# A change to a kernel

A Trainium2 kernel in Tile. Each change is traced through the code before it is run; then its result is given, and at the end why.

## The inputs

From the reference program:

~~~python
D_MODEL = 2048
BATCH = 1
SEQ = 256
DEPTH = 1
D_CONV = D_MODEL // 2
CONV_GROUPS = 16
CONV_WIDTH = 3
D_ATTN = D_MODEL - D_CONV
N_HEADS = 8
HEAD_DIM = D_ATTN // N_HEADS
D_MIX = D_CONV + D_ATTN
D_IN = 4 * D_CONV + 4 * D_ATTN
MOBA_BLOCK = 256
MOBA_TOPK = 3
Q_CHUNK = 64
EPS = 1e-6
CTX_LEN = 256
GRID_W = 64
HEAD_DIM_2 = 64
N_Q_HEADS = D_MODEL // (2 * HEAD_DIM_2)
N_KV_HEADS = N_Q_HEADS // 4
ATTN_WIDTH = N_Q_HEADS * HEAD_DIM_2
KV_WIDTH = N_KV_HEADS * HEAD_DIM_2
POOL_WINDOWS = (2, 4, 8, 16)
POOL_GROUPS = len(POOL_WINDOWS)
POOL_WIDTH = D_MODEL - ATTN_WIDTH
POOL_GROUP_DIM = POOL_WIDTH // POOL_GROUPS
MIX_WIDTH = ATTN_WIDTH + POOL_WIDTH
IN_WIDTH = ATTN_WIDTH + 2 * KV_WIDTH + POOL_WIDTH
D_FF = 4 * D_MODEL
WINDOW = 128
BLOCK = 128
ROPE_BASE = 10000.0
N_MOD = 6
NEG_INF = -1e30
_drawn_inputs = setup_inputs
def setup_inputs(seed=0):
    out = dict(first_inputs(seed))
    for name, value in second_inputs(seed + 1).items():
        if name != "x":
            out[name + "_2"] = value
    return out
def setup_inputs(seed=0):
    import zlib
    import numpy as np
    out = dict(_drawn_inputs(seed))
    spreads = {}
    factors = {'ctx_2': 4.045,
     'norm_attn_w_2': 8.0,
     'norm_mlp_w_2': 7.36,
     'attn_sink_2': 8.0,
     'pool_scale_2': 3.065,
     'final_norm_w_2': 2.915}
    for name, (base, spread) in spreads.items():
        noise = np.random.default_rng([zlib.crc32(name.encode()), seed]).standard_normal(out[name].shape)
        drawn = base * np.exp(spread * noise) if base else spread * noise
        out[name] = __import__('jax').numpy.asarray(drawn.astype(out[name].dtype))
    for name, factor in factors.items():
        out[name] = (out[name] * factor).astype(out[name].dtype)
    return out
~~~

## The kernel

This version passes the check below. Parts that the changes do not touch are left out, as marked.

~~~python
from contextlib import ExitStack
import numpy as np
import concourse.bass as bass
import concourse.tile as tile
from concourse import mybir
from concourse._compat import with_exitstack
F32 = mybir.dt.float32
F32R = mybir.dt.float32r
AF = mybir.ActivationFunctionType
OP = mybir.AluOpType
AX = mybir.AxisListType
PSUM = bass.MemoryType.PSUM
P = 128
S = 256
D = 2048
KT = D // P
DFF = 4 * D
EPS = 1e-6
NEG = -1e30
C_ID, C_TRI, C_ANTI = 0, 128, 256
# ... lines 21 to 32 left out
):
    nc = tc.nc
    mm = nc.tensor.matmul
    x, w_in, w_out = x[0], w_in[0], w_out[0]
# ... lines 37 to 47 stand in the diff
    masks = cp.tile([P, 3 * P], F32R, name="masks")
    ident_r, tri_r, anti_r = masks[:, 0:P], masks[:, P:2 * P], masks[:, 2 * P:]
    ones = cp.tile([P, P], F32, name="ones")
# ... lines 51 to 93 stand in the diff
        nc.vector.tensor_scalar(v, ss, 1.0 / n, EPS, op0=OP.mult, op1=OP.add)
        nc.scalar.activation(s, v, AF.Sqrt)
        nc.vector.reciprocal(s, s)
        t = pool.tile([P, width], F32, tag=tag + "t", name="rt")
        nc.vector.tensor_tensor(t, s, s, op=OP.mult)
        nc.vector.scalar_tensor_tensor(t, t, -0.5, v, op0=OP.mult, op1=OP.mult)
        nc.vector.scalar_tensor_tensor(dst, t, 1.5, s, op0=OP.add, op1=OP.mult)
    def nat_rstd(xt):
# ... lines 102 to 110 stand in the diff
        rstd(r, s2, D, 2, sp, "n")
        return r
    def row_bcast(dst, r):
        ps = aux("rb")
        for t in range(2):
            rb = st.tile([P, 512], F32, tag="junk", name="rbc", bufs=1)[:, 0:P]
            nc.vector.tensor_scalar(rb, ones, r[:, t:t + 1], None, op0=OP.mult)
            mm(ps[:, t * P:(t + 1) * P], rb, ident, start=True, stop=True)
        nc.scalar.copy(dst, ps[:, 0:S])
# ... lines 120 to 126 stand in the diff
                                           op0=OP.mult, op1=OP.mult)
            if sh is not None:
                nc.scalar.activation(act[:, 0, j], t[:, j], AF.Identity, bias=sh[:, k:k + 1])
# ... lines 130 to 140 stand in the diff
            L = st.tile([P, 2, 512], F32R, tag="wL", name="wL", bufs=3)
            split(H, L, raw[:, 2 * i:2 * i + 2])
            halves.append((H, L))
        return halves
    def t_group(ps, halves, act, first, last):
        for k in range(4):
            H, L = halves[k // 2]
            kk = k % 2
            ah, al = act[:, 0, k], act[:, 1, k]
# ... lines 150 to 157 left out
    def n_group(ps, halves, act, first, last):
        for k in range(4):
            H, L = halves[k // 2]
            kk = k % 2
            for t in range(2):
                ah, al = act[:, 0, k, t * P:(t + 1) * P], act[:, 1, k, t * P:(t + 1) * P]
# ... lines 164 to 215 stand in the diff
            ps = aux("tin")
            for j in range(2):
                for t in range(2):
# ... lines 219 to 248 stand in the diff
        sqa = p1.tile([P, S], F32, name="sqa")
        sqc = p1.tile([P, 2 * S], F32, name="sqc")
        def unit(kind, w, c0, acts, name, rate, rows=None):
            ps = psm.tile([P, 2, 512], F32, tag="main", name=name)
            n = len(acts)
# ... lines 254 to 262 stand in the diff
                for hh in range(4):
                    junk = st.tile([P, 512], F32, tag="junk", name="junk", bufs=1)
                    nc.scalar.activation(junk[:, 0:P], ps[:, t, hh * P:(hh + 1) * P], AF.Square,
                                         accum_out=ss[:, 4 * t + hh:4 * t + hh + 1])
            r = sp.tile([P, 8], F32, tag="qr", name="qr")
            rstd(r, ss, P, 8, sp, "q")
            qn = p1.tile([P, 2, 512], F32, tag="w4", name="qn", bufs=4)
# ... lines 270 to 274 left out
            qT = p1.tile([P, 4, S], F32, tag="w4", name=name, bufs=4)
# ... lines 276 to 285 left out
        def attn1(hd, qT, kT, v, hh):
            sc = aux("sc1")
            q0, q1 = qT[:, hh, 0:P], qT[:, hh, P:S]
            mm(sc[:, 0:P], q0, kT[:, hh, 0:P], start=True, stop=False, skip_group_check=True)
            mm(sc[:, 0:P], ident_r, tri_r, start=False, stop=False, skip_group_check=True)
            mm(sc[:, P:3 * P], q1, kT[:, hh, :], start=False, stop=False, skip_group_check=True)
            mm(sc[:, 2 * P:3 * P], ident_r, tri_r, start=False, stop=True, skip_group_check=True)
            mx = sp.tile([P, 2], F32, tag="mx", name="mx")
            nc.vector.reduce_max(mx[:, 0:1], sc[:, 0:P], axis=AX.X)
            nc.vector.reduce_max(mx[:, 1:2], sc[:, P:3 * P], axis=AX.X)
            nm = sp.tile([P, 2], F32, tag="nm", name="nm")
            nc.vector.tensor_scalar(nm, mx, -SC1, None, op0=OP.mult)
            pr = p1.tile([P, 3 * P], F32, tag="pr", name="pr", bufs=2)
            sm = sp.tile([P, 2], F32, tag="sm", name="sm")
            nc.scalar.activation(pr[:, 0:P], sc[:, 0:P], AF.Exp, bias=nm[:, 0:1], scale=SC1, accum_out=sm[:, 0:1])
            nc.scalar.activation(pr[:, P:3 * P], sc[:, P:3 * P], AF.Exp, bias=nm[:, 1:2], scale=SC1, accum_out=sm[:, 1:2])
# ... lines 302 to 312 stand in the diff
            nc.scalar.copy(yaT[:, hd], o[:, 0:S])
            if hd == 0:
                nc.scalar.activation(sqa, o[:, 0:S], AF.Square)
            else:
                sq = p1.tile([P, S], F32, tag="sqt", name="sqt")
                nc.scalar.activation(sq, o[:, 0:S], AF.Square)
                nc.vector.tensor_tensor(sqa, sqa, sq, op=OP.add)
        def mix_act(act, yT, gain_off, rBn, f0, sz):
            t = st.tile([P, 4, S], F32, tag="hs", name="hs", bufs=1)
            for j in range(4):
                nc.vector.scalar_tensor_tensor(t[:, j], yT[:, f0 + j], vt[:, gain_off + f0 + j:gain_off + f0 + j + 1],
                                               rBn, op0=OP.mult, op1=OP.mult)
            nc.vector.tensor_tensor(t, t, sz, op=OP.mult)
# ... lines 326 to 331 stand in the diff
            ps = unit(n_group, w_in, 6144 + 512 * half, h, "v_ps", RATE1)
            v = p1.tile([P, 2, 512], F32, tag="w4", name="v", bufs=4)
# ... lines 334 to 340 stand in the diff
            hc = p1.tile([P, 4, S], F32, tag="w4", name="hc", bufs=4)
            for i in range(2):
                nc.scalar.copy(hc[:, 2 * i:2 * i + 2], ps[:, i].rearrange("p (j s) -> p j s", j=2))
# ... lines 344 to 355 left out
            for i in range(2):
# ... lines 357 to 359 left out
                if half == 0 and i == 0:
                    nc.scalar.activation(sqc, y, AF.Square)
                else:
# ... lines 363 to 372 stand in the diff
                ps = unit(t_group, w_in, c0 + 512 * half, h, "z_ps", RATE1)
                sz = p1.tile([P, 4, S], F32, tag="w4", name="sz", bufs=4)
                for i in range(2):
                    nc.scalar.activation(sz[:, 2 * i:2 * i + 2], ps[:, i].rearrange("p (j s) -> p j s", j=2), AF.Silu)
# ... lines 377 to 404 stand in the diff
            for j in range(2):
                k = 2 * kp + j
                jj = k % 4
                t = p2.tile([P, S], F32, tag="ct", name="ct")
                nc.vector.scalar_tensor_tensor(t, ps[:, j], A_C[:, k:k + 1], rBx, op0=OP.mult, op1=OP.mult)
                nc.scalar.activation(a[:, 0, jj], t, AF.Identity, bias=SH_C[:, k:k + 1])
# ... lines 411 to 424 stand in the diff
        def pair_T(src, pr):
            ps = aux("pairT")
            for t in range(2):
# ... lines 428 to 430 left out
        LO, HI = slice(0, 64), slice(64, P)
        SIDES = ((LO, HI), (HI, LO))
        def rope(dst, ps, t, nh):
            src = ps.rearrange("p (h d) -> p h d", d=64)
            cos = rope_t[:, 0, t].unsqueeze(1).to_broadcast([P, nh, 64])
            m2 = p3.tile([P, 8, 64], F32, tag="t2", name="m2")
# ... lines 437 to 451 left out
        def kv_evac(ps, off, roped):
            kd = p3.tile([P, 2, 8, 64], F32, tag="w4", name="kd")
# ... lines 454 to 459 left out
            cs = slice(off * S, off * S + S)
            for pr in range(2):
                pk = pair_T(kd, pr)
                for i, (own, other) in enumerate(SIDES):
                    g = 2 * pr + i
                    for side in (own, other):
                        nc.scalar.copy(KH[side, g, cs], pk[own])
                        nc.vector.tensor_tensor(KL[side, g, cs], pk[own], KH[own, g, cs].bitcast(F32),
                                                op=OP.subtract)
        ps = unit(n_group, w_in2, 1024, hc_acts, "ckv", RATE3)
# ... lines 470 to 475 stand in the diff
            for t in range(2):
# ... lines 477 to 526 stand in the diff
                ps = unit(n_group, w_in2, 1536 + 512 * half, h2, "u2", RATE3)
                band = pp.tile([P, 2, 2, BW], F32, tag="band", name="band")
                nc.sync.dma_start(band, cst[:, C_BAND0:C_COS].rearrange("p (a g w) -> p a g w", a=2, g=4)[
                    :, :, 2 * half:2 * half + 2])
                pw = pp.tile([P, 2, 2, S], F32, tag="pw", name="pw")
                for gg in range(2):
                    nc.sync.dma_start(pw[:, gg], pool_w_2[0, 2 * half + gg].rearrange("(k p) d -> p k d", p=P))
                u = p3.tile([P, 2, 512], F32, tag="w4", name="u2s")
# ... lines 535 to 538 left out
                for gg in range(2):
                    g = 2 * half + gg
                    pl = aux("pool")
                    for ct in range(2):
# ... lines 543 to 545 left out
                        mm(pl[:, ct * S + S - BW:ct * S + S], u[:, 1, cs], band[:, 1, gg], start=False, stop=ct == 1,
                           skip_group_check=True)
                    pls = p3.tile([P, 2, S], F32, tag="t2", name="pls")
# ... lines 549 to 554 left out
                    for dt in range(2):
                        k = 2 * gg + dt
                        sc_ = vt[:, V_PS + 4 * half + k:V_PS + 4 * half + k + 1]
                        o = pm[:, dt * S:dt * S + S]
# ... lines 559 to 568 stand in the diff
                        xT[:, f], ps[:, j // 2, (j % 2) * S:(j % 2 + 1) * S], G_A[:, f:f + 1], xT[:, f],
                        op0=OP.mult, op1=OP.add)
# ... lines 571 to 584 stand in the diff
        with tc.tile_pool(name="pu", bufs=1) as pu:
            hm = []
            for g in range(4):
                a = pu.tile([P, 2, 4, S], F32R, name=f"hm{g}")
# ... lines 589 to 650 stand in the diff
    c[:, C_ID:C_ID + P] = np.eye(P, dtype=np.float32)
    c[:, C_TRI:C_TRI + P] = np.where(i[None, :] <= i[:, None], 0.0, NEG)
    c[:, C_ANTI:C_ANTI + P] = np.where(i[None, :] >= i[:, None], 0.0, NEG)
# ... lines 654 to 672 left out
_CST = _constants()
# ... lines 674 to 677 left out
def kernel(**inputs):
# ... lines 679 to 682 left out
    for name in _INS:
        a = np.ascontiguousarray(inputs[name])
        arrays[f"in_{name}_dram"] = a
        args.append(nc.dram_tensor(f"in_{name}_dram", a.shape, mybir.dt.from_np(a.dtype), kind="ExternalInput").ap())
    arrays["cst_dram"] = _CST
    args.append(nc.dram_tensor("cst_dram", _CST.shape, F32, kind="ExternalInput").ap())
    args.append(nc.dram_tensor("out_0_dram", (1, S, D), F32, kind="ExternalOutput").ap())
# ... lines 690 to 693 left out
~~~

## The check

Each version is built for the chip and then run in the instruction-level simulator with its race detector on. The run must end, and the outputs must be finite and agree with the reference within bounds. A version can fail by a data race, a semaphore race, a deadlock, NaN or inf, wrong values, a read of memory that it has not written, or a refusal by the build. The simulator fills memory that was never written with NaN and refuses most reads of bytes that still belong to an earlier tile. Tile gives a tile its slot at its first write; tiles of one tag take their slots in the order in which the code first writes them, while other ready work may be reordered; a deadlock over slots is found when the kernel is built.

## Change 1, to the kernel above

~~~diff
--- before.py
+++ after.py
@@ -37,11 +37,12 @@
     ctx_in, w_ada, w_in2, w_out2 = ctx_2[0], w_ada_2[0], w_in_2[0], w_out_2[0]
     w_up, w_down, out = w_mlp_up_2[0], w_mlp_down_2[0], out[0]
     cp = ctx.enter_context(tc.tile_pool(name="cp", bufs=1))
-    sp = ctx.enter_context(tc.tile_pool(name="small", bufs=4))
+    sp = ctx.enter_context(tc.tile_pool(name="small", bufs=3))
     st = ctx.enter_context(tc.tile_pool(name="stream", bufs=4))
     rp = ctx.enter_context(tc.tile_pool(name="resid", bufs=1))
     psm = ctx.enter_context(tc.tile_pool(name="psm", bufs=2, space=PSUM))
-    psx = ctx.enter_context(tc.tile_pool(name="psx", bufs=4, space=PSUM))
+    psx = ctx.enter_context(tc.tile_pool(name="psx", bufs=3, space=PSUM))
+    psa = ctx.enter_context(tc.tile_pool(name="psa", bufs=1, space=PSUM))
     def aux(name):
         return psx.tile([P, 512], F32, tag="aux", name=name)
     ident = cp.tile([P, P], F32, name="ident")
@@ -51,43 +52,45 @@
     vt = cp.tile([P, P], F32, name="vt")
     vt2 = cp.tile([P, 98], F32, name="vt2")
     silc = cp.tile([P, 32], F32, name="silc")
+    sil32 = cp.tile([P, KT, 32], F32, name="sil32")
     nsink = cp.tile([P, 16], F32, name="nsink")
     psink = cp.tile([P, 16], F32, name="psink")
     eps_t = cp.tile([P, 1], F32, name="eps_t")
     mod = cp.tile([P, 8, KT], F32, name="mod")
     xnat = [st.tile([P, D], F32, tag="raw", name=f"xnat{t}") for t in range(2)]
+    warm = cp.tile([P, 1], F32, name="warm")
+    nc.vector.memset(eps_t, EPS)
+    nc.scalar.activation(warm, eps_t, AF.Sqrt)
+    ini_cm = tc.tile_pool(name="ini", bufs=1, side="right")
+    ini = ini_cm.__enter__()
+    c0 = ini.tile([P, 3 * P], F32, name="c0")
+    v1 = ini.tile([P, P], F32, name="v1")
+    v2 = ini.tile([P, P], F32, name="v2")
+    nc.sync.dma_start(c0, cst[:, C_ID:C_ID + 3 * P])
     for t in range(2):
-        nc.sync.dma_start(xnat[t], x[t * P:(t + 1) * P, :])
-    with tc.tile_pool(name="ini", bufs=1) as ini:
-        c0 = ini.tile([P, 3 * P], F32, name="c0")
-        nc.sync.dma_start(c0, cst[:, C_ID:C_ID + 3 * P])
-        v1 = ini.tile([P, P], F32, name="v1")
-        v2 = ini.tile([P, P], F32, name="v2")
-        r = 0
-        for a, n in ((norm_gain, 16), (conv_out_gain, 8), (attn_out_gain, 8),
-                     (conv_w, 24), (norm_attn_w_2, 16), (norm_mlp_w_2, 16),
-                     (pool_scale_2, 8), (c_2, 16)):
-            flat = a[0].rearrange("a (n p) -> (a n) p", p=P) if len(a.shape) == 3 \
-                else a[0].rearrange("(n p) -> n p", p=P)
-            nc.sync.dma_start(v1[r:r + n, :], flat)
-            r += n
-        nc.sync.dma_start(v1[112:128, :], c_ctx_2.rearrange("(n p) -> n p", p=P))
-        nc.sync.dma_start(v2[0:96, :], b_ada_2[0].rearrange("(n p) -> n p", p=P))
-        nc.sync.dma_start(v2[96:97, :], q_norm_gain)
-        nc.sync.dma_start(v2[97:98, :], k_norm_gain)
-        nc.sync.dma_start(psink, attn_sink_2.to_broadcast([P, 16]))
-        nc.vector.memset(ones, 1.0)
-        nc.vector.memset(eps_t, EPS)
-        nc.vector.tensor_copy(ident, c0[:, 0:P])
-        nc.vector.tensor_copy(masks, c0)
-        nc.vector.tensor_scalar(nsink, psink, -1.0, None, op0=OP.mult)
-        pv = aux("pv")
-        nc.tensor.transpose(pv[:, 0:P], v1, ident)
-        nc.tensor.transpose(pv[:, P:P + 98], v2[0:98, :], ident[0:98, 0:98])
-        nc.vector.tensor_copy(vt, pv[:, 0:P])
-        nc.vector.tensor_copy(vt2, pv[:, P:P + 98])
+        for hf in range(2):
+            cs = slice(1024 * hf, 1024 * hf + 1024)
+            nc.sync.dma_start(xnat[t][:, cs], x[t * P:(t + 1) * P, cs])
+    v0 = ini.tile([KT, P], F32, name="v0")
+    ng = cp.tile([P, KT], F32, name="ng")
+    nc.sync.dma_start(v0, norm_gain[0].rearrange("(n p) -> n p", p=P))
+    raw0 = st.tile([P, 4, 512], F32, tag="raw", name="raw0")
+    nc.sync.dma_start(raw0, w_in[0:512, 5120:5632].rearrange("(k p) c -> p k c", p=P))
+    pre = [raw0]
+    nc.vector.memset(v1[0:16], 0.0)
+    r = 16
+    for a, n in ((conv_out_gain, 8), (attn_out_gain, 8),
+                 (conv_w, 24), (norm_attn_w_2, 16), (norm_mlp_w_2, 16),
+                 (pool_scale_2, 8), (c_2, 16)):
+        flat = a[0].rearrange("a (n p) -> (a n) p", p=P) if len(a.shape) == 3 \
+            else a[0].rearrange("(n p) -> n p", p=P)
+        nc.sync.dma_start(v1[r:r + n, :], flat)
+        r += n
+    nc.sync.dma_start(v1[112:128, :], c_ctx_2.rearrange("(n p) -> n p", p=P))
+    nc.vector.memset(ones, 1.0)
+    nc.vector.tensor_copy(ident, c0[:, 0:P])
+    nc.vector.tensor_copy(masks, c0)
     V_NG, V_CG, V_AG, V_CW, V_NA, V_NM, V_PS, V_C = 0, 16, 24, 32, 56, 72, 88, 96
-    nc.scalar.activation(silc, vt[:, V_C:V_C + 32], AF.Silu)
     def rstd(dst, ss, n, width, pool, tag):
         v = pool.tile([P, width], F32, tag=tag + "v", name="rv")
         s = pool.tile([P, width], F32, tag=tag + "s", name="rs")
@@ -102,9 +105,13 @@
         ss = sp.tile([P, 2, 4], F32, tag="nss", name="nss")
         for t in range(2):
             for j in range(4):
-                junk = st.tile([P, 512], F32, tag="junk", name="junk", bufs=1)
-                nc.scalar.activation(junk, xt[t][:, j * 512:(j + 1) * 512], AF.Square,
-                                     accum_out=ss[:, t, j:j + 1])
+                xs, o = xt[t][:, j * 512:(j + 1) * 512], ss[:, t, j:j + 1]
+                if j % 2 == 0:
+                    junk = st.tile([P, 512], F32, tag="junk", name="junk", bufs=1)
+                    nc.scalar.activation(junk, xs, AF.Square, accum_out=o)
+                else:
+                    junk = st.tile([P, 1024], F32, tag="hs", name="junk", bufs=1)[:, 0:512]
+                    nc.vector.scalar_tensor_tensor(junk, xs, 1.0, xs, op0=OP.mult, op1=OP.mult, accum_out=o)
         s2 = sp.tile([P, 2], F32, tag="ns2", name="ns2")
         nc.vector.reduce_sum(s2, ss, axis=AX.X)
         r = sp.tile([P, 2], F32, tag="nr", name="nr")
@@ -120,7 +127,7 @@
     def split(H, L, src):
         nc.scalar.copy(H, src)
         nc.vector.tensor_tensor(L, src, H.bitcast(F32), op=OP.subtract)
-    def hsplit(act, src, a, rB, sh, kts):
+    def hsplit(act, src, a, rB, sh, kts, fine=False):
         t = st.tile([P, 4, S], F32, tag="hs", name="hs", bufs=1)
         for j, k in enumerate(kts):
             nc.vector.scalar_tensor_tensor(t[:, j], src[:, j], a[:, k:k + 1], rB,
@@ -130,11 +137,16 @@
                 nc.vector.scalar_tensor_tensor(act[:, 1, j], t[:, j], sh[:, k:k + 1],
                                                act[:, 0, j].bitcast(F32),
                                                op0=OP.add, op1=OP.subtract)
-        if sh is None:
+            elif fine:
+                split(act[:, 0, j], act[:, 1, j], t[:, j])
+        if sh is None and not fine:
             split(act[:, 0], act[:, 1], t)
     def wgroup(w, r0, c0):
-        raw = st.tile([P, 4, 512], F32, tag="raw", name="raw")
-        nc.sync.dma_start(raw, w[r0:r0 + 512, c0:c0 + 512].rearrange("(k p) c -> p k c", p=P))
+        if pre:
+            raw = pre.pop()
+        else:
+            raw = st.tile([P, 4, 512], F32, tag="raw", name="raw")
+            nc.sync.dma_start(raw, w[r0:r0 + 512, c0:c0 + 512].rearrange("(k p) c -> p k c", p=P))
         halves = []
         for i in range(2):
             H = st.tile([P, 2, 512], F32R, tag="wH", name="wH", bufs=3)
@@ -164,52 +176,70 @@
                 mm(ps[:, t], ah, H[:, kk], start=first and k == 0, stop=False)
                 mm(ps[:, t], ah, L[:, kk], start=False, stop=False)
                 mm(ps[:, t], al, H[:, kk], start=False, stop=last and k == 3)
-    ada_q = []
-    def ada_prepare(pools):
-        def gen():
-            for ch, both in ((0, True), (1, True), (2, False), (3, False), (4, False), (5, False)):
-                acc = [pools[i].tile([P, D], F32, tag=f"acc{i}", name=f"acc{i}") for i in range(2 if both else 1)]
-                for k in range(KT):
-                    w = st.tile([P, D], F32, tag="raw", name="wada")
-                    nc.sync.dma_start(w, w_ada[k * P:(k + 1) * P, ch * D:(ch + 1) * D])
-                    for i, a in enumerate(acc):
-                        s = silc[:, 16 * i + k:16 * i + k + 1]
-                        if k == 0:
-                            nc.vector.tensor_scalar(a, w, s, None, op0=OP.mult)
-                        else:
-                            nc.vector.scalar_tensor_tensor(a, w, s, a, op0=OP.mult, op1=OP.add)
-                    if k < KT - 1:
-                        yield
-                for i, a in enumerate(acc):
-                    ada_finish(ch, i, a)
-                yield
-        return gen()
-    def ada_finish(ch, who, acc):
-        ps = aux("adas")
-        for j in range(4):
-            mm(ps[32 * j:32 * j + 32, :], ones[:, 0:32], acc[:, j * 512:(j + 1) * 512],
-               start=True, stop=True)
-        sb = st.tile([P, 512], F32, tag="adasb", name="adasb", bufs=1)
-        nc.scalar.copy(sb, ps)
-        pt = aux("adat")
-        for b in range(4):
-            nc.tensor.transpose(pt[:, b * P:(b + 1) * P], sb[:, b * P:(b + 1) * P], ident)
-        slot = {(0, 0): 0, (1, 0): 1, (0, 1): 2, (1, 1): 3, (2, 0): 4, (3, 0): 5, (4, 0): 6, (5, 0): 7}[(ch, who)]
-        m = mod[:, slot]
-        nc.vector.tensor_tensor(
-            m.rearrange("p (j b) -> p b j", j=4),
-            pt.rearrange("p (b j r) -> p b j r", b=4, j=4)[:, :, :, 0],
-            vt2[:, ch * KT:(ch + 1) * KT].rearrange("p (j b) -> p b j", j=4), op=OP.add)
-        if ch in (1, 4):
-            g = V_NA if ch == 1 else V_NM
-            nc.vector.scalar_tensor_tensor(m, m, 1.0, vt[:, g:g + KT], op0=OP.add, op1=OP.mult)
-    SH_A, A_A, SH_C, A_C, G_A, SH_M, A_M, G_M = [mod[:, i] for i in range(8)]
-    ada_budget = [0.0]
-    def ada_tick(gen, rate):
-        ada_budget[0] += rate
-        while ada_budget[0] >= 1.0:
-            ada_budget[0] -= 1.0
-            next(gen, None)
+    def ada_gen(pool, chunks, on_pe):
+        for ch in chunks:
+            if on_pe:
+                ps = psa.tile([P, 512], F32, tag="ada", name="adaps")
+            else:
+                acc = pool.tile([P, D], F32, tag="acc", name="acc")
+            for k in range(KT):
+                w = st.tile([P, D], F32, tag="raw", name="wada")
+                nc.sync.dma_start(w, w_ada[k * P:(k + 1) * P, ch * D:(ch + 1) * D])
+                if on_pe:
+                    for j in range(4):
+                        mm(ps[32 * j:32 * j + 32, :], sil32[:, k], w[:, j * 512:(j + 1) * 512],
+                           start=k == 0, stop=k == KT - 1)
+                elif k == 0:
+                    nc.vector.tensor_scalar(acc, w, silc[:, 0:1], None, op0=OP.mult)
+                else:
+                    nc.vector.scalar_tensor_tensor(acc, w, silc[:, k:k + 1], acc, op0=OP.mult, op1=OP.add)
+                if k < KT - 1:
+                    yield
+            if not on_pe:
+                ps = aux("adas")
+                for j in range(4):
+                    mm(ps[32 * j:32 * j + 32, :], ones[:, 0:32], acc[:, j * 512:(j + 1) * 512],
+                       start=True, stop=True)
+            sb = st.tile([P, 512], F32, tag="adasb", name="adasb", bufs=1)
+            nc.scalar.copy(sb, ps)
+            pt = psa.tile([P, 512], F32, tag="ada", name="adat") if on_pe else aux("adat")
+            for b in range(4):
+                nc.tensor.transpose(pt[:, b * P:(b + 1) * P], sb[:, b * P:(b + 1) * P], ident)
+            for who in range(2 if on_pe else 1):
+                m = mod[:, ch + 6 * who]
+                nc.vector.tensor_tensor(
+                    m.rearrange("p (j b) -> p b j", j=4),
+                    pt.rearrange("p (b j r) -> p b j r", b=4, j=4)[:, :, :, who],
+                    vt2[:, ch * KT:(ch + 1) * KT].rearrange("p (j b) -> p b j", j=4), op=OP.add)
+                if ch in (1, 4):
+                    g = V_NA if ch == 1 else V_NM
+                    nc.vector.scalar_tensor_tensor(m, m, 1.0, vt[:, g:g + KT], op0=OP.add, op1=OP.mult)
+            yield
+    SH_A, A_A, G_A, SH_M, A_M, G_M, SH_C, A_C = [mod[:, i] for i in range(8)]
+    ada_budget, ada_done = {"pe": 0.0, "dve": 0.0}, {"pe": 0, "dve": 0}
+    tasks, active = [], []
+    def tick(rate):
+        for g in list(active):
+            if next(g, "end") == "end":
+                active.remove(g)
+        if tasks:
+            g = tasks.pop(0)
+            if next(g, "end") != "end":
+                active.append(g)
+        for e, rt in zip(("pe", "dve"), rate):
+            ada_budget[e] += rt
+            while ada_budget[e] >= 1.0:
+                ada_budget[e] -= 1.0
+                ada_step(e)
+    def ada_step(e):
+        if next(ada[e], "end") != "end":
+            ada_done[e] += 1
+    def ada_until(e, steps):
+        while ada_done[e] < steps:
+            ada_step(e)
+    def flush():
+        while tasks or active:
+            tick((0, 0))
     xT = rp.tile([P, KT, S], F32, name="xT")
     def transpose_in(src, tts, dst_fn):
         for kp in range(KT // 2):
@@ -219,30 +249,60 @@
                     nc.tensor.transpose(ps[:, j * S + t * P:j * S + (t + 1) * P],
                                         src[t][:, (2 * kp + j) * P:(2 * kp + j + 1) * P], ident)
             dst_fn(kp, ps.rearrange("p (j s) -> p j s", j=2))
-    def sq_rstdB(sq_acc, rB, n):
-        m = sq_acc.shape[1] // S
+    def sq_rstdB(sqs, rB, n):
+        sl = [q[:, i * S:(i + 1) * S] for q in sqs for i in range(q.shape[1] // S)]
         ps = aux("ssb")
-        for i in range(m):
-            mm(ps[:, 0:S], ones, sq_acc[:, i * S:(i + 1) * S], start=i == 0, stop=i == m - 1)
+        for i, q in enumerate(sl):
+            mm(ps[:, 0:S], ones, q, start=i == 0, stop=i == len(sl) - 1)
         rstd(rB, ps[:, 0:S], n, S, st1, "b")
     st1 = ctx.enter_context(tc.tile_pool(name="st1", bufs=1))
-    acc1_cm = tc.tile_pool(name="acc1", bufs=1, side="right")
-    ada = ada_prepare([rp, acc1_cm.__enter__()])
+    ada = {"pe": ada_gen(rp, (0, 1), True), "dve": ada_gen(rp, (2, 3, 4, 5), False)}
     act_cm = tc.tile_pool(name="act", bufs=6)
     ap_ = act_cm.__enter__()
     def new_act(name):
         return ap_.tile([P, 2, 4, S], F32R, tag="act", name=name)
+    def square_sum(pool, tpool, xs, n, i, sqs):
+        if n == 0 and i == 0:
+            sqs.append(pool.tile([P, 2 * S], F32, name="sq0"))
+            nc.scalar.activation(sqs[0], xs, AF.Square)
+        elif n == 3:
+            sqs.append(pool.tile([P, 2 * S], F32, name=f"sql{i}"))
+            nc.scalar.activation(sqs[-1], xs, AF.Square)
+        else:
+            sq = tpool.tile([P, 2 * S], F32, tag="t2", name="sq")
+            nc.scalar.activation(sq, xs, AF.Square)
+            nc.vector.tensor_tensor(sqs[0], sqs[0], sq, op=OP.add)
+    def put_x(kp, ps):
+        (nc.scalar.copy if kp % 2 else nc.vector.tensor_copy)(xT[:, 2 * kp:2 * kp + 2], ps)
     r0 = nat_rstd(xnat)
+    transpose_in(xnat, 2, put_x)
+    pv = aux("pv")
+    nc.tensor.transpose(pv[:, 0:KT], v0, ident[0:KT, 0:KT])
+    nc.vector.tensor_copy(ng, pv[:, 0:KT])
     rB = st1.tile([P, S], F32, tag="rB", name="rB0")
     row_bcast(rB, r0)
-    def put_x(kp, ps):
-        nc.scalar.copy(xT[:, 2 * kp:2 * kp + 2], ps)
-    transpose_in(xnat, 2, put_x)
     h = []
     for g in range(4):
         a = new_act(f"h{g}")
-        hsplit(a, xT[:, 4 * g:4 * g + 4], vt[:, V_NG:V_NG + KT], rB, None, range(4 * g, 4 * g + 4))
+        hsplit(a, xT[:, 4 * g:4 * g + 4], ng, rB, None, range(4 * g, 4 * g + 4), g == 0)
         h.append(a)
+    def late_vectors():
+        nc.sync.dma_start(v2[0:96, :], b_ada_2[0].rearrange("(n p) -> n p", p=P))
+        nc.sync.dma_start(v2[96:97, :], q_norm_gain)
+        nc.sync.dma_start(v2[97:98, :], k_norm_gain)
+        nc.sync.dma_start(psink, attn_sink_2.to_broadcast([P, 16]))
+        nc.vector.tensor_scalar(nsink, psink, -1.0, None, op0=OP.mult)
+        pv = aux("pv2")
+        nc.tensor.transpose(pv[:, 0:98], v2[0:98, :], ident[0:98, 0:98])
+        nc.vector.tensor_copy(vt2, pv[:, 0:98])
+        nc.tensor.transpose(pv[:, P:2 * P], v1, ident)
+        nc.vector.tensor_copy(vt, pv[:, P:2 * P])
+        nc.scalar.activation(silc, vt[:, V_C:V_C + 32], AF.Silu)
+        nc.vector.memset(sil32, 0.0)
+        for i in range(2):
+            nc.vector.tensor_copy(sil32[:, :, i], silc[:, 16 * i:16 * i + 16])
+        yield
+    tasks.append(late_vectors())
     with tc.tile_pool(name="p1", bufs=1) as p1:
         yaT = p1.tile([P, 8, S], F32, name="yaT")
         ycT = p1.tile([P, 8, S], F32, name="ycT")
@@ -254,9 +314,9 @@
             for g in range(n):
                 halves = wgroup(w, (rows[g] if rows else g) * 512, c0)
                 kind(ps, halves, acts[g], g == 0, g == n - 1)
-                ada_tick(ada, rate)
+                tick(rate)
             return ps
-        RATE1 = 0.56
+        RATE1 = (0.55, 0.3)
         def qk_evac(ps, gain_col, name):
             ss = sp.tile([P, 8], F32, tag="qss", name="qss")
             for t in range(2):
@@ -302,11 +362,13 @@
             nc.vector.reciprocal(sm, sm)
             nc.vector.tensor_scalar(pr[:, 0:P], pr[:, 0:P], sm[:, 0:1], None, op0=OP.mult)
             nc.vector.tensor_scalar(pr[:, P:3 * P], pr[:, P:3 * P], sm[:, 1:2], None, op0=OP.mult)
+            yield
             pt = aux("pt1")
             for b in range(3):
                 nc.tensor.transpose(pt[:, b * P:(b + 1) * P], pr[:, b * P:(b + 1) * P], ident)
             pT = p1.tile([P, 3 * P], F32, tag="pT", name="pT", bufs=2)
             nc.vector.tensor_copy(pT, pt[:, 0:3 * P])
+            yield
             o = aux("o1")
             mm(o[:, 0:S], v[:, 0, hh * P:(hh + 1) * P], pT[:, 0:S], start=True, stop=False, skip_group_check=True)
             mm(o[:, P:S], v[:, 1, hh * P:(hh + 1) * P], pT[:, S:S + P], start=False, stop=True, skip_group_check=True)
@@ -326,6 +388,8 @@
             split(act[:, 0], act[:, 1], t)
         for half in range(2):
             ps = unit(n_group, w_in, 5120 + 512 * half, h, "k_ps", RATE1)
+            if half == 0:
+                ini_cm.__exit__(None, None, None)
             kT = qk_evac(ps, 97, "kT")
             ps = unit(n_group, w_in, 4096 + 512 * half, h, "q_ps", RATE1)
             qT = qk_evac(ps, 96, "qT")
@@ -334,7 +398,7 @@
             for t in range(2):
                 nc.scalar.copy(v[:, t], ps[:, t])
             for hh in range(4):
-                attn1(4 * half + hh, qT, kT, v, hh)
+                tasks.append(attn1(4 * half + hh, qT, kT, v, hh))
         for half in range(2):
             f0 = 4 * half
             ps = unit(t_group, w_in, 512 * half, h, "hc_ps", RATE1)
@@ -363,10 +427,11 @@
                     sq = p1.tile([P, 2 * S], F32, tag="sqt2", name="sqt2")
                     nc.scalar.activation(sq, y, AF.Square)
                     nc.vector.tensor_tensor(sqc, sqc, sq, op=OP.add)
+        flush()
         rBa = p1.tile([P, S], F32, name="rBa")
-        sq_rstdB(sqa, rBa, D // 2)
+        sq_rstdB([sqa], rBa, D // 2)
         rBc = p1.tile([P, S], F32, name="rBc")
-        sq_rstdB(sqc, rBc, D // 2)
+        sq_rstdB([sqc], rBc, D // 2)
         y = [None] * 4
         for which, c0, yT, goff, rBn in ((1, 7168, yaT, V_AG, rBa), (0, 3072, ycT, V_CG, rBc)):
             for half in range(2):
@@ -377,28 +442,25 @@
                 a = new_act("ya")
                 mix_act(a, yT, goff, rBn, 4 * half, sz)
                 y[2 * which + half] = a
-    RATE2 = 0.8
+    RATE2 = (0, 0.2)
     with tc.tile_pool(name="p2", bufs=1) as p2:
-        sq2 = p2.tile([P, 2 * S], F32, name="sq2")
-        def acc_sq(pool, sq2, xs, first, tag):
-            if first:
-                nc.scalar.activation(sq2, xs, AF.Square)
-            else:
-                sq = pool.tile([P, 2 * S], F32, tag=tag, name="sq")
-                nc.scalar.activation(sq, xs, AF.Square)
-                nc.vector.tensor_tensor(sq2, sq2, sq, op=OP.add)
-        cnat = [st.tile([P, D], F32, tag="raw", name=f"cnat{t}") for t in range(2)]
-        for n in range(4):
-            ps = unit(t_group, w_out, 512 * n, [y[2], y[3], y[0], y[1]], "wo_ps", RATE2, rows=(2, 3, 0, 1))
-            for i in range(2):
-                xs = xT[:, 4 * n + 2 * i:4 * n + 2 * i + 2]
-                nc.vector.tensor_tensor(xs, ps[:, i].rearrange("p (j s) -> p j s", j=2), xs, op=OP.add)
-                acc_sq(p2, sq2, xs, n == 0 and i == 0, "sq")
+        sqs = []
+        cnat = [p2.tile([P, D], F32, name=f"cnat{t}") for t in range(2)]
         for t in range(2):
             nc.sync.dma_start(cnat[t], ctx_in[t * P:(t + 1) * P, :])
+        def w_out_part(acts, rows, last):
+            for n in range(4):
+                ps = unit(t_group, w_out, 512 * n, acts, "wo_ps", RATE2, rows=rows)
+                for i in range(2):
+                    xs = xT[:, 4 * n + 2 * i:4 * n + 2 * i + 2]
+                    nc.vector.tensor_tensor(xs, ps[:, i].rearrange("p (j s) -> p j s", j=2), xs, op=OP.add)
+                    if last:
+                        square_sum(p2, p2, xs, n, i, sqs)
+        w_out_part(y[2:4], (2, 3), False)
         rc = nat_rstd(cnat)
         rBx = p2.tile([P, S], F32, name="rBx")
         row_bcast(rBx, rc)
+        ada_until("pe", 32)
         hc_acts = [new_act(f"hc{g}") for g in range(4)]
         def put_c(kp, ps):
             a = hc_acts[kp // 2]
@@ -411,14 +473,14 @@
                 nc.vector.scalar_tensor_tensor(a[:, 1, jj], t, SH_C[:, k:k + 1], a[:, 0, jj].bitcast(F32),
                                                op0=OP.add, op1=OP.subtract)
         transpose_in(cnat, 2, put_c)
+        w_out_part(y[0:2], (0, 1), True)
         rB2 = st1.tile([P, S], F32, tag="rB", name="rB2")
-        sq_rstdB(sq2, rB2, D)
-    acc1_cm.__exit__(None, None, None)
-    RATE3 = 0.8
+        sq_rstdB(sqs, rB2, D)
+    RATE3 = (0, 0.5)
     with tc.tile_pool(name="p3", bufs=1) as p3:
         KH = p3.tile([P, 4, 512], F32R, name="KH")
         KL = p3.tile([P, 4, 512], F32R, name="KL")
-        QA = p3.tile([P, 16, S], F32R, name="QA")
+        QA = [None] * 4
         vw = p3.tile([P, 2, 2, S], F32, name="vw")
         rope_t = p3.tile([P, 2, 2, 64], F32, name="rope_t")
         nc.sync.dma_start(rope_t.rearrange("p a t d -> p (a t d)"), cst[:, C_COS:C_END])
@@ -470,6 +532,50 @@
         kv_evac(ps, 1, False)
         ps = unit(n_group, w_in2, 1024, h2, "kv", RATE3)
         kv_evac(ps, 0, True)
+        pair_pT = {}
+        def attn2(hq):
+            g, i, pair = hq // 4, hq % 2, hq // 2
+            prs = []
+            for t in range(2):
+                sc = aux("sc2")
+                q = QA[g][:, hq % 4, t * P:(t + 1) * P]
+                mm(sc, q, KH[:, g], start=True, stop=False, skip_group_check=True)
+                mm(sc, q[SIDES[i][0]], KL[SIDES[i][0], g], start=False, stop=False, skip_group_check=True)
+                blk = sc[:, P:S] if t == 0 else sc[:, 0:P]
+                mm(blk, ident_r, tri_r if t == 0 else anti_r, start=False, stop=True, skip_group_check=True)
+                mx = sp.tile([P, 1], F32, tag="mx2", name="mx2")
+                nc.vector.reduce_max(mx, sc, axis=AX.X)
+                nm = sp.tile([P, 1], F32, tag="nm2", name="nm2")
+                nc.vector.tensor_scalar(nm, mx, -0.125, nsink[:, hq:hq + 1], op0=OP.mult, op1=OP.min)
+                pr = p3.tile([P, 512], F32, tag="pr2", name="pr2", bufs=3)
+                sm = sp.tile([P, 2], F32, tag="sm2", name="sm2")
+                nc.scalar.activation(pr, sc, AF.Exp, bias=nm, scale=0.125, accum_out=sm[:, 0:1])
+                nc.scalar.activation(sm[:, 1:2], nm, AF.Exp, bias=psink[:, hq:hq + 1])
+                rs = sp.tile([P, 1], F32, tag="rs2", name="rs2")
+                nc.vector.tensor_tensor(rs, sm[:, 0:1], sm[:, 1:2], op=OP.add)
+                nc.vector.reciprocal(rs, rs)
+                nc.vector.tensor_scalar(pr, pr, rs, None, op0=OP.mult)
+                prs.append(pr)
+            yield
+            pT = p3.tile([P, 4, S], F32, tag="pT2", name="pT2", bufs=2)
+            for t in range(2):
+                pt = aux("pt2")
+                for b in range(4):
+                    nc.tensor.transpose(pt[:, b * P:(b + 1) * P], prs[t][:, b * P:(b + 1) * P], ident)
+                nc.scalar.copy(pT[:, :, t * P:(t + 1) * P], pt.rearrange("p (b s) -> p b s", b=4))
+            pair_pT[hq] = pT
+            yield
+            if i == 0:
+                return
+            pTs = (pair_pT.pop(hq - 1), pair_pT.pop(hq))
+            o = aux("o2")
+            for b in range(4):
+                vv = vw[:, b // 2, b % 2, g * 64:(g + 1) * 64]
+                for ii in range(2):
+                    mm(o[64 * ii:64 * ii + 64, 0:S], vv, pTs[ii][:, b], start=b == 0, stop=b == 3)
+            a = mixa[pair // 4]
+            split(a[:, 0, pair % 4], a[:, 1, pair % 4], o[:, 0:S])
+        mixa = [None, None]
         for half in range(2):
             ps = unit(n_group, w_in2, 512 * half, h2, "q2", RATE3)
             qd = p3.tile([P, 2, 8, 64], F32, tag="w4", name="qd")
@@ -477,50 +583,15 @@
                 rope(qd[:, t], ps[:, t], t, 8)
             for pr in range(4):
                 pq = pair_T(qd, pr)
+                if pr % 2 == 0:
+                    QA[2 * half + pr // 2] = p3.tile([P, 4, S], F32R, tag="QA", name="QA", bufs=3)
+                qa = QA[2 * half + pr // 2]
                 for i, (own, other) in enumerate(SIDES):
-                    hq = 8 * half + 2 * pr + i
-                    nc.scalar.copy(QA[own, hq], pq[own])
-                    nc.vector.tensor_tensor(QA[other, hq], pq[own], QA[own, hq].bitcast(F32), op=OP.subtract)
-        mixa = [new_act(f"mixa{i}") for i in range(2)]
-        def attn2(pair):
-            g = pair // 2
-            pTs = []
-            for i in range(2):
-                hq = 2 * pair + i
-                pT = p3.tile([P, 4, S], F32, tag="pT2", name="pT2", bufs=2)
-                for t in range(2):
-                    sc = aux("sc2")
-                    q = QA[:, hq, t * P:(t + 1) * P]
-                    mm(sc, q, KH[:, g], start=True, stop=False, skip_group_check=True)
-                    mm(sc, q[SIDES[i][0]], KL[SIDES[i][0], g], start=False, stop=False, skip_group_check=True)
-                    blk = sc[:, P:S] if t == 0 else sc[:, 0:P]
-                    mm(blk, ident_r, tri_r if t == 0 else anti_r, start=False, stop=True, skip_group_check=True)
-                    mx = sp.tile([P, 1], F32, tag="mx2", name="mx2")
-                    nc.vector.reduce_max(mx, sc, axis=AX.X)
-                    nm = sp.tile([P, 1], F32, tag="nm2", name="nm2")
-                    nc.vector.tensor_scalar(nm, mx, -0.125, nsink[:, hq:hq + 1], op0=OP.mult, op1=OP.min)
-                    pr = p3.tile([P, 512], F32, tag="pr2", name="pr2", bufs=2)
-                    sm = sp.tile([P, 2], F32, tag="sm2", name="sm2")
-                    nc.scalar.activation(pr, sc, AF.Exp, bias=nm, scale=0.125, accum_out=sm[:, 0:1])
-                    nc.scalar.activation(sm[:, 1:2], nm, AF.Exp, bias=psink[:, hq:hq + 1])
-                    rs = sp.tile([P, 1], F32, tag="rs2", name="rs2")
-                    nc.vector.tensor_tensor(rs, sm[:, 0:1], sm[:, 1:2], op=OP.add)
-                    nc.vector.reciprocal(rs, rs)
-                    nc.vector.tensor_scalar(pr, pr, rs, None, op0=OP.mult)
-                    pt = aux("pt2")
-                    for b in range(4):
-                        nc.tensor.transpose(pt[:, b * P:(b + 1) * P], pr[:, b * P:(b + 1) * P], ident)
-                    nc.vector.tensor_copy(pT[:, :, t * P:(t + 1) * P], pt.rearrange("p (b s) -> p b s", b=4))
-                pTs.append(pT)
-            o = aux("o2")
-            for b in range(4):
-                vv = vw[:, b // 2, b % 2, g * 64:(g + 1) * 64]
-                for i in range(2):
-                    mm(o[64 * i:64 * i + 64, 0:S], vv, pTs[i][:, b], start=b == 0, stop=b == 3)
-            a = mixa[pair // 4]
-            split(a[:, 0, pair % 4], a[:, 1, pair % 4], o[:, 0:S])
-        for pair in range(8):
-            attn2(pair)
+                    hq = (2 * pr + i) % 4
+                    nc.scalar.copy(qa[own, hq], pq[own])
+                    nc.vector.tensor_tensor(qa[other, hq], pq[own], qa[own, hq].bitcast(F32), op=OP.subtract)
+            mixa[half] = new_act(f"mixa{half}")
+            tasks += [attn2(8 * half + i) for i in range(8)]
         mixp = [None, None]
         with tc.tile_pool(name="pp", bufs=1) as pp:
             for half in range(2):
@@ -559,10 +630,17 @@
                         nc.scalar.activation(a[:, 0, k], o, AF.Copy, scale=sc_)
                         nc.vector.scalar_tensor_tensor(a[:, 1, k], o, sc_, a[:, 0, k].bitcast(F32),
                                                        op0=OP.mult, op1=OP.subtract)
-        sq3 = p3.tile([P, 2 * S], F32, tag="w4", name="sq3")
+        sqs = []
+        pq_cm = tc.tile_pool(name="pq", bufs=1)
+        pq_ = pq_cm.__enter__()
         for part, acts, rows in ((0, mixp, (2, 3)), (1, mixa, (0, 1))):
+            if part == 1:
+                flush()
+            ada_until("dve", 16)
             for n in range(4):
-                ps = unit(t_group, w_out2, 512 * n, acts, "wo2", RATE3, rows=rows)
+                if part == 1 and n == 2:
+                    ada_until("dve", 48)
+                ps = unit(t_group, w_out2, 512 * n, acts, "wo2", (0, 0.7 if part == 0 else 0.9 if n < 2 else 0), rows=rows)
                 for j in range(4):
                     f = 4 * n + j
                     nc.vector.scalar_tensor_tensor(
@@ -571,14 +649,10 @@
                 if part == 1:
                     for i in range(2):
                         xs = xT[:, 4 * n + 2 * i:4 * n + 2 * i + 2]
-                        if n == 0 and i == 0:
-                            nc.scalar.activation(sq3, xs, AF.Square)
-                        else:
-                            sq = p3.tile([P, 2 * S], F32, tag="t2", name="sq3t")
-                            nc.scalar.activation(sq, xs, AF.Square)
-                            nc.vector.tensor_tensor(sq3, sq3, sq, op=OP.add)
+                        square_sum(pq_, p3, xs, n, i, sqs)
         rB3 = st1.tile([P, S], F32, tag="rB", name="rB3")
-        sq_rstdB(sq3, rB3, D)
+        sq_rstdB(sqs, rB3, D)
+        pq_cm.__exit__(None, None, None)
     act_cm.__exit__(None, None, None)
     with tc.tile_pool(name="hid", bufs=1) as hp:
         hidden = [hp.tile([P, 4, S], F32, name=f"hid{i}") for i in range(16)]
@@ -589,62 +663,77 @@
                 hsplit(a, xT[:, 4 * g:4 * g + 4], A_M, rB3, SH_M, range(4 * g, 4 * g + 4))
                 hm.append(a)
             for n in range(16):
-                ps = unit(t_group, w_up, 512 * n, hm, "up", 0.6)
+                ps = unit(t_group, w_up, 512 * n, hm, "up", (0, 0.3 if n else 0))
                 for i in range(2):
                     o = ps[:, i].rearrange("p (j s) -> p j s", j=2)
                     hs_ = hidden[n][:, 2 * i:2 * i + 2]
                     nc.scalar.activation(hs_, o, AF.Relu)
                     nc.scalar.activation(hs_, hs_, AF.Square)
-            for _ in range(100):
-                if next(ada, "end") == "end":
-                    break
+            ada_until("dve", 64)
         with tc.tile_pool(name="pd", bufs=1) as pd:
             x3 = [pd.tile([P, D], F32, name=f"x3{t}") for t in range(2)]
-            for t in range(2):
+            gB = pd.tile([P, D], F32, name="gB")
+            def prepare():
+                for t in range(2):
+                    for kq in range(4):
+                        ps = aux("x3t")
+                        for j in range(4):
+                            nc.tensor.transpose(ps[:, j * P:(j + 1) * P], xT[:, 4 * kq + j, t * P:(t + 1) * P], ident)
+                        nc.scalar.copy(x3[t][:, kq * 512:(kq + 1) * 512], ps)
+                        yield
                 for kq in range(4):
-                    ps = aux("x3t")
+                    ps = aux("gB")
                     for j in range(4):
-                        nc.tensor.transpose(ps[:, j * P:(j + 1) * P], xT[:, 4 * kq + j, t * P:(t + 1) * P], ident)
-                    nc.scalar.copy(x3[t][:, kq * 512:(kq + 1) * 512], ps)
-            gB = pd.tile([P, D], F32, name="gB")
-            for kq in range(4):
-                ps = aux("gB")
-                for j in range(4):
-                    k = 4 * kq + j
-                    gb = st.tile([P, 512], F32, tag="junk", name="rbc", bufs=1)[:, 0:P]
-                    nc.vector.tensor_scalar(gb, ones, G_M[:, k:k + 1], None, op0=OP.mult)
-                    mm(ps[:, j * P:(j + 1) * P], gb, ident, start=True, stop=True)
-                nc.scalar.copy(gB[:, kq * 512:(kq + 1) * 512], ps)
+                        k = 4 * kq + j
+                        gb = st.tile([P, 512], F32, tag="junk", name="rbc", bufs=1)[:, 0:P]
+                        nc.vector.tensor_scalar(gb, ones, G_M[:, k:k + 1], None, op0=OP.mult)
+                        mm(ps[:, j * P:(j + 1) * P], gb, ident, start=True, stop=True)
+                    nc.scalar.copy(gB[:, kq * 512:(kq + 1) * 512], ps)
+                    yield
+            tasks += [iter(())] * 2 + [prepare()]
             ss = sp.tile([P, 2, 4], F32, tag="fss", name="fss")
             for n in range(4):
                 ps = psm.tile([P, 2, 512], F32, tag="main", name="dn")
-                for g in range(16):
-                    a = pd.tile([P, 2, 4, S], F32R, tag="da", name="da", bufs=2)
-                    split(a[:, 0], a[:, 1], hidden[g])
-                    halves = wgroup(w_down, 512 * g, 512 * n)
-                    n_group(ps, halves, a, g == 0, g == 15)
                 cs = slice(512 * n, 512 * n + 512)
                 fw = pd.tile([P, 512], F32, tag="fw", name="fw")
                 nc.sync.dma_start(fw, final_norm_w_2.rearrange("(a d) -> a d", a=1)[:, cs].to_broadcast([P, 512]))
+                for g in range(16):
+                    halves = wgroup(w_down, 512 * g, 512 * n)
+                    acts = []
+                    for i in range(2):
+                        a = (pd if g % 2 else hp).tile([P, 2, 2, S], F32R, tag="da", name="da", bufs=2)
+                        split(a[:, 0], a[:, 1], hidden[g][:, 2 * i:2 * i + 2])
+                        acts.append(a)
+                    for t, k in ([(t, k) for t in range(2) for k in range(4)] if n == 3 and g == 15 else
+                                 [(t, k) for k in range(4) for t in range(2)]):
+                        H, L = halves[k // 2]
+                        kk = k % 2
+                        ah, al = [acts[k // 2][:, i, kk, t * P:(t + 1) * P] for i in range(2)]
+                        mm(ps[:, t], ah, H[:, kk], start=g == 0 and k == 0, stop=False)
+                        mm(ps[:, t], ah, L[:, kk], start=False, stop=False)
+                        mm(ps[:, t], al, H[:, kk], start=False, stop=g == 15 and k == 3)
+                    tick((0, 0))
                 for t in range(2):
-                    m = pd.tile([P, 512], F32, tag="dm", name="dm")
+                    xs = x3[t][:, cs]
+                    m = st.tile([P, 1024], F32, tag="hs", name="dm", bufs=1)[:, 0:512]
                     nc.vector.tensor_tensor(m, ps[:, t], gB[:, cs], op=OP.mult)
-                    nc.vector.tensor_tensor(x3[t][:, cs], x3[t][:, cs], m, op=OP.add)
+                    nc.vector.tensor_tensor(xs, xs, m, op=OP.add)
                     junk = st.tile([P, 512], F32, tag="junk", name="junk", bufs=1)
-                    nc.scalar.activation(junk, x3[t][:, cs], AF.Square, accum_out=ss[:, t, n:n + 1])
-                    nc.vector.tensor_tensor(x3[t][:, cs], x3[t][:, cs], fw, op=OP.mult)
-            s2 = sp.tile([P, 2], F32, tag="ns2", name="ns2")
-            nc.vector.reduce_sum(s2, ss, axis=AX.X)
-            r = sp.tile([P, 2], F32, tag="nr", name="nr")
-            rstd(r, s2, D, 2, sp, "n")
-            for t in range(2):
-                for hf in range(2):
-                    cs = slice(1024 * hf, 1024 * hf + 1024)
-                    if hf:
-                        nc.scalar.activation(x3[t][:, cs], x3[t][:, cs], AF.Copy, scale=r[:, t:t + 1])
-                    else:
-                        nc.vector.tensor_scalar(x3[t][:, cs], x3[t][:, cs], r[:, t:t + 1], None, op0=OP.mult)
-                    nc.sync.dma_start(out[t * P:(t + 1) * P, cs], x3[t][:, cs])
+                    nc.scalar.activation(junk, xs, AF.Square, accum_out=ss[:, t, n:n + 1])
+                    if n < 3:
+                        nc.vector.tensor_tensor(xs, xs, fw, op=OP.mult)
+                        continue
+                    s1 = sp.tile([P, 1], F32, tag="ns1", name="ns1")
+                    nc.vector.reduce_sum(s1, ss[:, t], axis=AX.X)
+                    r = sp.tile([P, 1], F32, tag="nr1", name="nr1")
+                    rstd(r, s1, D, 1, sp, "f")
+                    rows = slice(t * P, (t + 1) * P)
+                    nc.scalar.activation(x3[t][:, 0:512], x3[t][:, 0:512], AF.Copy, scale=r)
+                    nc.sync.dma_start(out[rows, 0:512], x3[t][:, 0:512])
+                    nc.vector.tensor_scalar(x3[t][:, 512:1536], x3[t][:, 512:1536], r, None, op0=OP.mult)
+                    nc.sync.dma_start(out[rows, 512:1536], x3[t][:, 512:1536])
+                    nc.vector.scalar_tensor_tensor(xs, xs, r, fw, op0=OP.mult, op1=OP.mult)
+                    nc.sync.dma_start(out[rows, cs], xs)
 def _constants():
     c = np.zeros((P, C_END), np.float32)
     i = np.arange(P)
~~~

### Trace

1. The hunks, in order.
- `sp` bufs 4→3; `psx` 4→3; new PSUM pool `psa` (1 slot).
- Start-up: `sil32`, `warm`, `ng`, `v0`; `ini` kept open; `raw0` prefetched under tag "raw"; rows 0:16 of `v1` zeroed.
- `nat_rstd`: odd `j` moves to VectorE, junk under tag "hs".
- `hsplit` gains `fine`; `wgroup` pops `pre`.
- `ada_gen` replaces `ada_prepare`; tags "ada" and "acc"; new order of `mod` slots; `tick`, `ada_until`, `flush`.
- `sq_rstdB` takes lists; `square_sum`; `late_vectors` fills `vt`, `vt2`, `silc`, `sil32`, `psink`, `nsink`.
- `attn1` becomes a generator; `ini` closes after the first unit; `flush()` before `rBa`.
- p2: `cnat` moves into `p2`; `w_out` runs in two parts.
- p3: `QA` becomes 4 tiles in 3 slots; `attn2` per head, "pr2" bufs 3; pool `pq`.
- MLP: `prepare()` as a task, "da" tiles in `pd` and `hp`, final norm per row block.

2. PSUM space. `psm` 2 × 2 banks, `psx` 3, `psa` 1: 8 of 8. On "ada", `adaps` is released by `nc.scalar.copy(sb, ps)`, then `adat` takes the slot, then the chunk-1 `adaps`. Each release precedes the next first write.

3. PE accumulation. Each `j` writes `ps[32 * j:32 * j + 32, :]` with `start=k == 0`. The Trainium skill, "PSUM — Partial Sum Buffer", states that a first matmul clears bits only on the quadrants it writes, so the four groups are independent, and the bank is private across yields. `sil32[:, k]` is [128, 32], with column 0 = `silc[:, k]` and column 1 = `silc[:, 16 + k]`. After the transpose, `r = who` picks that column. Slot `ch + 6 * who` gives 0, 1, 6, 7 = SH_A, A_A, SH_C, A_C, and chunks 2 to 5 give G_A, SH_M, A_M, G_M, as the new unpacking lists them.

4. First writes. `pre.pop()` serves the first `wgroup`, (w_in, 0, 5120), equal to `raw0`. Tag "raw" holds xnat0, xnat1, raw0: 3 of 4. Tick 1 runs `late_vectors` before the ada loop, and the first ada step comes at tick 2 (0.55 × 2 = 1.1), so `sil32` is written first. `qk_evac` reads `vt2` after tick 4. `ini` closes after its last reader, in tick 1.

5. Ada counts. Each chunk has 16 yields, and the 16th follows the write of `mod`. Phase 1 has 16 units, 64 ticks: pe budget 35.2 ≥ 32, dve about 19. G_A needs 16, A_M needs 48 and G_M needs 64, each forced by `ada_until` before its reader. `ada_until("pe", 32)` precedes `put_c`; the lines building `h2` are left out.

6. `attn1` slots. Heads 0 to 3 start at ticks a to a+3 inside the next unit; the stages run at +0, +1, +2. "pr" of head h is read at h+1, before head h+2 writes at h+2. "pT" of head h is read at h+2, when actives run oldest first. Two slots suffice. On "w4" (4 slots), half 0 leaves kT0, qT0, v0 live, qn(k1) takes the fourth slot, and kT1 waits for a release. Heads 2 and 3 finish at the ticks of the q unit, coded after kT1's write; do they depend on it? kT0 and qT0 are last read in stage 0 of head 3, the last tick of the k1 unit, before `qk_evac`. That frees two slots in time.

7. `attn2` timeline. Call the ticks of the second q2 unit T1 to T4. Heads 0 to 3 start there and read QA[0]. QA[2] takes the third slot; QA[3] needs QA[0], last read at T4, earlier in code. Heads 4 to 15 start at T5 to T16. "pr2": head h writes 2 tiles at its tick, and head h−1's pair is read in the same tick before it, so the live count is 2 plus releases already coded.

8. "pT2" with 2 slots. Head h starts at tick h+1, writes pT at h+2 and runs its last stage at h+3. An odd head h reads pT(h−1) and pT(h) at h+3. pT(h+1) is written at tick (h+1)+2 = h+3, the same tick. `active` holds [h, h+1] in that order, so head h's reads come first in code. With h = 1: tick 4 runs head 1's `o` matmuls, then head 2 writes its pT into pT0's slot. pT3 at tick 5 takes pT1's slot, already released. No cycle.

9. Tag "act", 6 slots. In p2, `hc_acts` (4) are written while y[0], y[1] are live for the later `w_out_part(y[0:2], ...)`; y[2], y[3] were released by the first part: 6 of 6. In p3, h2 has 4 tiles, written while hc_acts wait for the "ckv" unit; the old order had that too, with y gone, and the lines are left out. With hc released, h2 holds 4 until the second u2 unit ends at T12. mixa0 is first written at T4 (5 live). mixp0 is written after T8, if it comes from `new_act` (line left out): 6 live. When is mixa1 first written? Pair 4 is head 9, last stage at tick 12 = T12, which follows `kind(ps, halves, acts[3], ...)`; h2[0] was last read before T9. A slot is free. mixp1 follows T12. The count peaks at 6 without a cycle.

10. Tag "t2" and "w4" in `p3`: `attn2` uses neither. `flush()` at part 1 completes mixa before its reader. `square_sum` gives sq0 (n = 0 to 2) plus sql0, sql1: all 16 k-tiles, 6 slices into `mm`.

11. "aux" with 3 slots. `put_c`, `kv_evac` and the pool section hold at most 2 and contain no tick. No aux tile lives across a yield in the printed code.

12. Down projection. Tick 1 pops an empty iterator, and so does tick 2. `prepare` has 12 yields, ticks 3 to 14, within the 16 ticks of n = 0, so `x3` and `gB` exist before `m`. Start flags are per bank `t`. At n = 3 columns 0:1536 already carry `fw` and take `r`; the last block takes both. `ss[:, t]` is complete at that point.

13. Operands and space. `accum_out` on `scalar_tensor_tensor` is new; the Trainium skill does not say whether this form takes it. The new tag "da" in `hp` adds 2 × 4 KiB to a pool that `pu` sits beside, while `p2` gains 16 KiB and `acc1` (8 KiB) goes. Per partition: `st` 32+12+12+4+2+2 = 64, `rp` 24, `cp` about 6, `st1` 3, `hp` 72, `pu` 32: about 201 KiB plus `sp`, under about 208. In p1: act 48, p1 about 16+16+3+3+3+9, `ini` 3: about 199.

14. Weighing. No fault is certain in the printed lines. The riskiest new access is pT(h+1) into a 2-slot tag, closed by `for g in list(active):` running the older head first. Open risks are SBUF space in p3, which cannot be summed, and the accumulator form. The forecast is a pass, with a build refusal next.

Verdict before the run: it passes the check (chance of passing: 66 in 100).

### Result

The version passed the check.

## Why change 1 passed

A near version deadlocked:

~~~text
DeadlockException: Deadlock detected!
Tile band_7127 (needed by I-7128, InstDMACopy from kernel.py::600) is waiting for a slot of tag 'band' (without tag= or offset=, a tile's tag is its name) of pool 'pp' (bufs=1); all of that tag's slots are held by band_6740.
Tile pw_7129 (needed by I-7130, InstDMACopy from kernel.py::604) is waiting for a slot of tag 'pw' (without tag= or offset=, a tile's tag is its name) of pool 'pp' (bufs=1); all of that tag's slots are held by pw_6742.
Tile adas_3583 (needed by I-3584, InstMatmult from kernel.py::201) is waiting for a slot of tag 'ada' of pool 'psa' (bufs=1); all of that tag's slots are held by adaps_2054.
[cut]
~~~

From that version to this one:

~~~diff
--- before.py
+++ after.py
@@ -197,5 +197,5 @@
                     yield
             if not on_pe:
-                ps = psa.tile([P, 512], F32, tag="ada", name="adas")
+                ps = aux("adas")
                 for j in range(4):
                     mm(ps[32 * j:32 * j + 32, :], ones[:, 0:32], acc[:, j * 512:(j + 1) * 512],
@@ -203,5 +203,5 @@
             sb = st.tile([P, 512], F32, tag="adasb", name="adasb", bufs=1)
             nc.scalar.copy(sb, ps)
-            pt = psa.tile([P, 512], F32, tag="ada", name="adat")
+            pt = psa.tile([P, 512], F32, tag="ada", name="adat") if on_pe else aux("adat")
             for b in range(4):
                 nc.tensor.transpose(pt[:, b * P:(b + 1) * P], sb[:, b * P:(b + 1) * P], ident)
~~~

The easiest place to break was the new one-slot PSUM pool `psa`, because two generators run interleaved through `tick`. On tag "ada", `adaps` holds the slot across the 15 yields of a chunk and is released only by `nc.scalar.copy(sb, ps)`.

With `RATE1 = (0.55, 0.3)`, the pe generator opens chunk 1 at step 17, about tick 31, and ends it at step 32, about tick 59. The dve generator ends its first chunk at step 16, about tick 54, inside that window.

In the near version that step wrote `psa.tile([P, 512], F32, tag="ada", name="adas")`. The message says `adas_3583` waits for the slot held by `adaps_2054`, likely the chunk-1 tile. Its remaining matmuls and its copy are coded later. The edge that ties them behind `adas` is cut from the message; likely it is the one-slot tag "adasb", whose dve tile is written first and needs `adas`. The waits on 'band' and 'pw' are likely downstream.

The rule comes from the message and the check: when all of a tag's slots are held, a tile gets a slot only on release, and tiles of one tag are first written in code order. Here `ps = aux("adas")` and `if on_pe else aux("adat")` leave "ada" to the pe generator alone, whose tiles follow one another. That deadlock was found at build, so no program existed.

The trace in hindsight. Step 2 decided it: `adaps`, `adat`, next `adaps`, each released before the next first write. It did not say that this order holds because the dve generator uses `aux`; step 11 only found that no "aux" tile lives across a yield, and step 14 placed the main risk on "pT2" instead.

Step 13 has false numbers. `st1` holds the tags "rB", "bv", "bs" and "bt" at 1 KiB each, so 4 KiB and not 3, and the first sum is about 202 KiB, still under about 208. `p2` gains 20 KiB and not 16, because `sql0` and `sql1` add 2 KiB each to the two `cnat` tiles.

Steps 5, 9 and 11 rested on left-out lines (`h2`, `mixp`, `kv_evac`, the pool section). The result settles the SBUF space of `p3` and the `accum_out` form for the build and simulator; on a chip, not run.

To carry over. When generators are interleaved and one holds a tile of a one-slot tag across its yields, run the tick counts and check that no other generator takes a tile of that tag inside the window.
